# A change to a kernel

A Trainium2 kernel in raw Bass. Each change is traced through the code before it is run; then its result is given, and at the end why.

## The inputs

From the reference program:

~~~python
D_MODEL = 1024
BATCH = 1
SEQ = 512
DEPTH = 1
D_MIX = D_MODEL
D_MLSTM = D_MIX // 2
D_POOL = D_MIX - D_MLSTM
N_MLSTM_HEADS = 4
HEAD_DIM = D_MLSTM // N_MLSTM_HEADS
POOL_WINDOWS = (2, 4, 8, 16)
N_POOL_GROUPS = len(POOL_WINDOWS)
POOL_GROUP_DIM = D_POOL // N_POOL_GROUPS
N_DIRS = 2
N_GATE_COLS = N_DIRS * 2 * N_MLSTM_HEADS
D_IN_PROJ = 4 * D_MLSTM + N_GATE_COLS + D_POOL
D_FF = 4 * D_MODEL
CHUNK = 128
EPS = 1e-6
SSD_EXPAND = 2
D_INNER = SSD_EXPAND * D_MODEL
SSD_HEAD_DIM = 64
SSD_HEADS = D_INNER // SSD_HEAD_DIM
SSD_GROUPS = 4
SSD_HEADS_PER_GROUP = SSD_HEADS // SSD_GROUPS
SSD_STATE = 128
SSD_CONV = 4
SSD_CHUNK = 128
SSD_CONV_DIM = D_INNER + 2 * SSD_GROUPS * SSD_STATE
MLA_HEADS = 16
MLA_Q_LORA = 256
MLA_KV_LORA = 128
MLA_NOPE = 64
MLA_ROPE = 32
MLA_QK_DIM = MLA_NOPE + MLA_ROPE
MLA_V_DIM = 64
MLA_WIDTH = MLA_HEADS * MLA_V_DIM
ROPE_THETA = 10000.0
ATTN_Q_BLOCK = 128
D_FF_2 = 2816
FFN_CONV = 3
NORM_EPS = 1e-6
OFF_Z = D_INNER
def setup_inputs(seed=0):
    out = dict(first_inputs(seed))
    for name, value in second_inputs(seed + 1).items():
        if name != "x":
            out[name + "_2"] = value
    return out
def setup_inputs(seed=0):
    import zlib
    import numpy as np
    out = dict(_drawn_inputs(seed))
    spreads = {}
    factors = {'b_igate': 8.0,
     'g_head': 4.433,
     'norm_mix_g_2': 3.298,
     'conv_ssd_b_2': 4.123,
     'ssd_norm_g_2': 19.63,
     'q_a_norm_g_2': 8.0,
     'kv_a_norm_g_2': 8.0,
     'q_norm_g_2': 8.0,
     'k_norm_g_2': 8.0,
     'gate_b_2': 8.0,
     'norm_ffn_g_2': 11.54,
     'conv_ffn_b_2': 12.9,
     'd_skip_2': 42.096}
    for name, (base, spread) in spreads.items():
        noise = np.random.default_rng([zlib.crc32(name.encode()), seed]).standard_normal(out[name].shape)
        drawn = base * np.exp(spread * noise) if base else spread * noise
        out[name] = __import__('jax').numpy.asarray(drawn.astype(out[name].dtype))
    for name, factor in factors.items():
        out[name] = (out[name] * factor).astype(out[name].dtype)
    return out
~~~

## The kernel

This version passes the check below. Parts that the changes do not touch are left out, as marked.

~~~python
import numpy as np
import concourse.bass as bass
import concourse.mybir as mybir
P = 128
S = 512
D = 1024
KT = D // P
TOK = S // P
EPS = 1e-6
H1, DH = 4, 128
G1 = 36
WINDOWS = (2, 4, 8, 16)
SSD_H, SSD_P, SSD_G, XS_T, BC_T, TAPS = 32, 64, 4, 16, 8, 4
QH, QK, NOPE, ROPE, VD = 16, 96, 64, 32, 64
HU = 8
UP_T, TAPS_F = 22, 3
PAD = 8
SLAB = 16 * P
PHASES = [("q", 2), ("k", 2), ("v", 2), ("o", 2), ("u", 2), ("out", 4), ("ff1a", 8), ("ff2a", 8), ("ff1b", 8),
          ("ff2b", 8), ("misc", 2), ("xbc", 12), ("z", 8), ("gates", 8), ("ssd", 8), ("uq", 2), ("ukv", 2),
          ("mla", 4), ("wo", 4), ("upa", 16), ("downa", 8), ("upb", 6), ("downb", 4)]
WIDE = ("ff2a", "ff2b", "ssd", "downa")
OWN_BANKS = ("uq", "ukv")
SLAB0, SLABS, FREED, N_SLABS, _freed, _freed_wide = {}, {}, {}, 0, 0, 2
for _name, _n in PHASES:
    SLAB0[_name], SLABS[_name] = N_SLABS, _n
    N_SLABS += _n
    if _name in WIDE:
        FREED[_name], _freed_wide = _freed_wide, _freed_wide + _n
    elif _name not in OWN_BANKS:
        FREED[_name], _freed = _freed, _freed + 2 * _n
COLS, N_COLS = {}, 0
# ... lines 33 to 39 left out
def build(nc, x_d, slabs_d, ada_d, cols_d, gate_w_d, pool_w_d, consts_d, inv_d, rope_d, qkg_d, out_d):
    f32, f32r, bf16 = mybir.dt.float32, mybir.dt.float32r, mybir.dt.bfloat16
    ALU, ACT, AX = mybir.AluOpType, mybir.ActivationFunctionType, mybir.AxisListType
    base = (nc.sbuf_base + 31) // 32 * 32
    K = 1024
    def at(name, shape, dt, offset):
        return nc.alloc_sbuf_tensor_at(name, [P] + shape, dt, offset=base + offset)
# ... lines 47 to 51 left out
    h_hi, h_lo = h[:, 0:KT, :], h[:, KT:, :]
    A = 96 * K
    Z = A + 106 * K
    cols = at("cols", [N_COLS], f32, Z)
    consts = at("consts", [4, P], f32, Z + 1920)
    ident, keep_up, keep_low, causal = (consts[:, n, :] for n in range(4))
    mod = at("mod", [48], f32, Z + 3968)
    gain = at("gain", [16], f32, Z + 4160)
    small = at("small", [16], f32, Z + 4224)
    eps, c_act = small[:, 0:1], small[:, 8:16]
    mean = at("mean", [P], f32, Z + 4288)
    ones = at("ones", [P], f32, Z + 4800)
    kr_col = at("kr_col", [TOK, ROPE], f32, Z + 5312)
# ... lines 65 to 70 left out
    UW = S + 2 * PAD
# ... lines 72 to 98 left out
    xbc = at("xbc", [XS_T + BC_T, S], f32, A)
# ... lines 100 to 104 left out
    sm = at("sm", [1280], f32, A + 88 * K)
    p2 = at("p2", [2, 1280], f32, A + 93 * K)
    drow = at("drow", [4, S], f32, A + 88 * K)
    acum = at("acum", [S], f32, A + 103 * K)
    nac_col = at("nac_col", [TOK, SSD_H], f32, A + 105 * K)
    dt_col = at("dt_col", [TOK, SSD_H], f32, A + 105 * K + 512)
    rope = at("rope", [2, TOK, ROPE // 2], f32, A + 87 * K)
    qk_g = at("qk_g", [2, QK], f32, A + 104 * K)
    zt = at("zt", [2, S], f32, A + 88 * K)
    ys_hi = at("ys_hi", [XS_T, S], f32r, A + 56 * K)
    ys_lo = at("ys_lo", [XS_T, S], f32r, A)
    mix = at("mix", [8, S], f32, A + 32 * K)
    gm = at("gm", [8, S], f32, A + 88 * K)
    q2 = at("q2", [QH, S], f32, 64 * K)
    k2 = at("k2", [QH, S], f32, A)
# ... lines 120 to 123 left out
    tsq = at("tsq", [HU, QK], f32, A + 84 * K)
    trope = at("trope", [4, HU, ROPE // 2], f32, A + 54 * K)
    stat = at("stat", [3, HU], f32, A + 87 * K + 512)
    p3 = [at(f"p3_{n}", [1280], f32, A + (72, 48)[n] * K) for n in range(2)]
    pt = [at(f"pt_{n}", [1280], f32, A + (77, 82)[n] * K) for n in range(2)]
    mx = at("mx", [2, 3, TOK], f32, A + 87 * K + 640)
    mask16 = at("mask16", [2, P], bf16, A + 55 * K)
    att = at("att", [QH, S], f32r, 64 * K)
    ao = at("ao", [S], f32, A + 53 * K)
    mt = at("mt", [S], f32, A + 84 * K)
    mm_hi = at("mm_hi", [8, S], f32r, A)
    mm_lo = at("mm_lo", [8, S], f32r, A + 16 * K)
    sq_l = at("sq_l", [2, S], f32, A + 56 * K)
# ... lines 137 to 143 left out
    banks = [nc.alloc_psum_tensor(f"bank{n}", [P, S], f32) for n in range(8)]
    sems = {}
    def sem(name):
        if name not in sems:
            sems[name] = nc.alloc_semaphore(name)
        return sems[name]
    def col(name, n=0, first=0, rows=P):
        return cols[first:first + rows, bass.ds(COLS[name] + n, 1)]
    class Steps:
        def __init__(self, eng, name):
            self.eng, self.sem, self.n, self.turn, self.per = eng, sem(name), 0, 0, 0
        def __call__(self, ins):
            self.n += 1
            ins.then_inc(self.sem, 1)
            self.eng.wait_ge(self.sem, self.per * self.turn + self.n)
        def tell(self, ins, name, value):
            ins.then_inc(sem(name), 1)
            self.eng.wait_ge(sem(name), value)
        def loop(self, turn, per):
            self.turn, self.per, self.start = turn, per, self.n
        def end(self, turns):
            assert self.n - self.start == self.per, (self.n - self.start, self.per)
            self.n, self.turn, self.per = self.start + self.per * turns, 0, 0
    def spans(back):
        out, used = [], 0
        for j in range(TOK):
            lo, hi = (0, P * (j + 1)) if back else (P * j, S)
            out.append((j, lo, hi, used))
            used += hi - lo
        return out
    def beside():
        out, used = [], S
        for j in range(TOK - 1):
            lo = P * (j + 1)
            out.append((j, lo, S, used))
            used += S - lo
        return out
    block = nc.Block()
    with block:
        @block.sync
        def _(sp):
            sp.dma_start(cols[:], cols_d).then_inc(sem("cols_in"), 16)
            for k in range(0, KT, 4):
                sp.dma_start(x[:, k:k + 4, :], x_d[:, k:k + 4, :]).then_inc(sem("x_in"), 16)
            sp.dma_start(consts[:], consts_d).then_inc(sem("consts_in"), 16)
            sp.dma_start(gw[:], gate_w_d).then_inc(sem("gate_w_in"), 16)
            sp.dma_start(pool_w[:], pool_w_d).then_inc(sem("pool_w_in"), 16)
            for slot in range(2):
                sp.dma_start(raw[:, slot, :], slabs_d[slot, :, :]).then_inc(sem(f"raw_in{slot}"), 16)
            with sp.Fori(1, N_SLABS // 2) as i:
                for slot in range(2):
                    sp.wait_ge(sem("w_split"), 2 * i + slot - 1)
                    sp.dma_start(raw[:, slot, :], slabs_d[2 * i + slot, :, :]).then_inc(sem(f"raw_in{slot}"), 16)
            for m in range(KT):
# ... lines 198 to 201 left out
        def _(pool):
            def split(slot, nth):
                pool.tensor_tensor(w_hi[:, slot, :], raw[:, slot, :], ones[:, 0:1].to_broadcast([P, SLAB]),
                                   ALU.mult).then_inc(sem("w_head"), 1)
                pool.wait_ge(sem("w_head"), nth)
                pool.tensor_tensor(w_lo[:, slot, :], raw[:, slot, :], w_hi[:, slot, :].bitcast(f32),
                                   ALU.subtract).then_inc(sem("w_split"), 1)
# ... lines 209 to 215 left out
                    pool.wait_ge(sem("tile_done"), 4 * i + 2 * slot - 2)
                    pool.wait_ge(sem("w_split"), 2 * i + slot - 1)
                    split(slot, 2 * i + slot + 1)
        @block.scalar
        def _(act):
            do = Steps(act, "act_step")
            n_sq, n_root = 0, 0
            def fn(out, in_, f, **kw):
                return act.activation(out, in_, f, **kw)
            def tile_ready(name, t):
                act.wait_ge(sem("tile_done"), 2 * SLAB0[name] + t + 1)
            def free(ins, name, t):
                do.tell(ins, "bank_free", FREED[name] + t + 1)
            def squares(tiles, buf):
                nonlocal n_sq
                for tile in tiles:
                    if n_sq >= 2:
                        act.wait_ge(sem("sq_used"), n_sq - 1)
                    n_sq += 1
                    do.tell(fn(buf[:, (n_sq - 1) % 2, :], tile, ACT.Square), "sq_ready", n_sq)
            def root(buf, bank=7):
                nonlocal n_root
                act.wait_ge(sem("sq_used"), n_sq)
                if n_root:
                    act.wait_ge(sem("root_used"), n_root)
                n_root += 1
                do.tell(fn(buf[:], banks[bank][:], ACT.Sqrt, bias=eps), "root_ready", n_root)
            def norm():
                squares([x[:, k, :] for k in range(KT)], sq)
                root(rs)
            def heads(stage, shift=None):
                for k in range(KT):
                    n = KT * (stage - 1) + k + 1
                    act.wait_ge(sem("h_scaled"), n)
                    src = (t0, t1)[k % 2]
                    if shift is None:
                        do.tell(fn(h_hi[:, k, :], src[:], ACT.Copy), "h_head", n)
                    else:
                        do.tell(fn(h_hi[:, k, :], src[:], ACT.Identity, bias=mod[:, shift + k:shift + k + 1]), "h_head", n)
# ... lines 255 to 312 left out
                        act.wait_ge(sem("tile_done"), 4 * i + 2 * SLAB0[name] + t + 1)
# ... lines 314 to 332 left out
            with act.Fori(0, SLABS[name] // 2) as i:
                for t in range(4):
                    act.wait_ge(sem("tile_done"), 4 * i + 2 * SLAB0[name] + t + 1)
                    if t >= 2:
                        act.wait_ge(sem("conv_done"), 4 * i + t - 1)
# ... lines 338 to 342 left out
                    do.tell(fn(xbc[:, 4 * i + t, :], cacc[:, t % 2, :], ACT.Silu), "xbc_ready", 4 * i + t + 1)
            act.wait_ge(sem("dt_turned"), 1)
            for b, place in ((4, nac_col), (5, dt_col)):
                do(fn(place[:], banks[b][:, 0:P].rearrange("p (t g) -> p t g", t=TOK), ACT.Copy))
            do.tell(fn(kr_col[:], banks[6][:].rearrange("p (t g) -> p t g", t=TOK)[:, :, 64:64 + ROPE], ACT.Copy),
                    "dt_col_ready", 1)
            for hd in range(SSD_H):
                act.wait_ge(sem("diagonal_made"), hd + 1)
                e2 = p2[:, hd % 2, :]
                for j, lo, hi, used in beside():
                    do(fn(e2[:, used:used + hi - lo], banks[4 + hd % 2][:, lo:hi], ACT.Exp, bias=nac_col[:, j, hd:hd + 1]))
                do.tell(fn(e2[:, 0:S], e2[:, 0:S], ACT.Exp), "e2_made", hd + 1)
            act.wait_ge(sem("ys_made"), XS_T)
            name = "z"
            with act.Fori(0, SLABS[name] // 2) as i:
                for t in range(4):
                    act.wait_ge(sem("tile_done"), 4 * i + 2 * SLAB0[name] + t + 1)
                    if t >= 2:
                        act.wait_ge(sem("z_used"), 4 * i + t - 1)
                    else:
                        act.wait_ge(sem("z_used"), 4 * i)
                    do.tell(fn(zt[:, t % 2, :], banks[t % 2][:], ACT.Silu), "bank_free", 4 * i + FREED[name] + t + 1)
            act.wait_ge(sem("z_used"), XS_T)
            for g in range(SSD_G):
                squares([xbc[:, 4 * g + k, :] for k in range(4)], sq)
                root(rs)
            act.wait_ge(sem("root_used"), 8 + SSD_G)
            for t in range(16):
                tile_ready("gates", t)
# ... lines 372 to 380 left out
            def unit_in(n):
                keys, c, tok = n // 8, n // 4 % 2, n % 4
                if n % 2:
                    act.wait_ge(sem("tile_done"), 2 * (SLAB0["uq"] + n // 4) + n % 4 // 2 + 1)
                else:
                    act.wait_ge(sem("unit_done"), n // 2 + 1)
# ... lines 387 to 401 left out
            def unit_out(n):
                keys, c, tok = n // 8, n // 4 % 2, n % 4
                act.wait_ge(sem("heads_turned"), n + 1)
                for half in range(2):
                    h0 = 8 * c + 4 * half
                    ins = fn((k2 if keys else q2)[0:QK, h0:h0 + 4, P * tok:P * tok + P],
                             banks[4 + 2 * (n % 2) + half][0:QK, :].rearrange("p (h t) -> p h t", h=4), ACT.Copy)
                    if half:
                        do.tell(ins, "heads_ready", n + 1)
                    else:
                        do(ins)
# ... lines 413 to 449 left out
                            act.wait_ge(sem("tile_done"), 4 * i + 2 * SLAB0[name] + t + 1)
# ... lines 451 to 456 left out
        def _(dve):
            do = Steps(dve, "dve_step")
            n_root = 0
            n_x = 0
            def free(ins, name, t, which="bank_free"):
                do.tell(ins, which, FREED[name] + t + 1)
            def split(hi, lo, src):
                do(dve.tensor_copy(hi, src))
                return dve.tensor_tensor(lo, src, hi.bitcast(f32), ALU.subtract)
            def inverse_root(buf):
                nonlocal n_root
                n_root += 1
                dve.wait_ge(sem("root_ready"), n_root)
                do(dve.reciprocal(buf[:], buf[:]))
            def add_to_x(name, gate=None, wide=False):
                for m in range(KT):
                    s = SLAB0[name] + (m if wide else m // 2)
                    dve.wait_ge(sem("tile_done"), 2 * s + (2 if wide else m % 2 + 1))
                    bank = banks[(2 if wide else 0) + m % 2]
                    if gate is None:
                        ins = dve.tensor_tensor(x[:, m, :], bank[:], x[:, m, :], ALU.add)
                    else:
                        ins = dve.scalar_tensor_tensor(x[:, m, :], bank[:], mod[:, gate + m:gate + m + 1], x[:, m, :],
                                                       ALU.mult, ALU.add)
                    free(ins, name, m, "bank_free_wide" if wide else "bank_free")
            def told_x():
                nonlocal n_x
                n_x += 1
                do.tell(dve.tensor_copy(small[:, 2:3], small[:, 0:1]), "x_ready", n_x)
            def modulated(stage, scale, shift=None):
                inverse_root(rs)
                first = KT * (stage - 1)
                def scaled(k):
                    do.tell(dve.scalar_tensor_tensor((t0, t1)[k % 2][:], x[:, k, :], scale(k), rs[:], ALU.mult, ALU.mult),
                            "h_scaled", first + k + 1)
                scaled(0)
                for k in range(KT):
                    if k + 1 < KT:
                        scaled(k + 1)
                    dve.wait_ge(sem("h_head"), first + k + 1)
                    src, head = (t0, t1)[k % 2][:], h_hi[:, k, :].bitcast(f32)
                    if shift is None:
# ... lines 499 to 501 left out
                                                       ALU.add, ALU.subtract)
                    do.tell(ins, "h_ready", first + k + 1)
                do.tell(dve.tensor_copy(small[:, 2:3], small[:, 0:1]), "root_used", n_root)
            do(dve.memset(small[:], EPS))
            do(dve.memset(ones[:], 1.0))
            do.tell(dve.memset(mean[:], 1.0 / D), "set", 1)
            for n in range(2):
                do.tell(dve.memset(small[:, 3:4], 0.0), "bank_free_wide", n + 1)
            dve.wait_ge(sem("c_ready"), 1)
            for n in range(3 * KT):
                third, k = n // KT, n % KT
                dve.wait_ge(sem(f"ada_in{n % 6}"), 16 * (n // 6) + 16)
                acc = ada_acc[:, 2048 * third:2048 * third + 2048]
# ... lines 515 to 542 left out
            def scan(out, data0, data1, first, op0, op1, initial):
                rows_ = slice(first, first + H1)
                turn = slice(None, None, -1) if first else slice(None)
                do(dve.tensor_tensor_scan(out[rows_, turn], data0[rows_, turn], data1[rows_, turn], initial, op0, op1))
# ... lines 547 to 558 left out
            dve.wait_ge(sem("consts_in"), 16)
# ... lines 560 to 614 left out
                        dve.wait_ge(sem("bank_free"), 4 * i + FREED[up] + t + 1)
# ... lines 616 to 630 left out
            dve.wait_ge(sem("bank_free"), FREED["misc"] + 4)
# ... lines 632 to 647 left out
            with dve.Fori(0, SLABS["xbc"] // 2) as i:
                do.loop(i, 4 * (TAPS - 1))
                for t in range(4):
                    n = 4 * i + t
                    dve.wait_ge(sem("bank_free"), 4 * i + FREED["xbc"] + t + 1)
                    if t >= 2:
                        dve.wait_ge(sem("xbc_ready"), 4 * i + t - 1)
# ... lines 655 to 668 left out
                tok, quad = n // 4, n % 4
                dve.wait_ge(sem("xs_turned"), n + 1)
                scale = dt_col[:, tok, 8 * quad:8 * quad + 8].unsqueeze(2).to_broadcast([P, 8, SSD_P])
                do.tell(dve.tensor_tensor(xdt[:, tok, S * quad:S * quad + S].rearrange("p (h e) -> p h e", h=8),
                                          banks[n % 4][:].rearrange("p (h e) -> p h e", h=8), scale, ALU.mult),
                        "xdt_made", n + 1)
            def diagonal_exponents(hd):
                dve.wait_ge(sem("bc2_done"), hd + 1)
                if hd >= 2:
                    dve.wait_ge(sem("pv2_done"), hd - 1)
                for j in range(TOK):
                    part = slice(P * j, P * j + P)
                    ins = dve.tensor_scalar(p2[:, hd % 2, part], banks[4 + hd % 2][:, part], nac_col[:, j, hd:hd + 1], 0.0,
                                            ALU.add, ALU.min)
                    if j < TOK - 1:
                        do(ins)
                    else:
                        do.tell(ins, "diagonal_made", hd + 1)
            diagonal_exponents(0)
            for hd in range(SSD_H):
                g = hd // 8
                if hd % 8 == 0:
                    dve.wait_ge(sem("s2_done"), g + 1)
                    for j, lo, hi, used in beside():
                        do(dve.tensor_copy(sm[:, used:used + hi - lo], banks[j][:, lo:hi]))
                    for j in range(TOK):
                        part = slice(P * j, P * j + P)
                        ins = dve.tensor_tensor(sm[:, part], banks[j][:, part], keep_up, ALU.mult)
                        if j < TOK - 1:
                            do(ins)
                        else:
                            do.tell(ins, "sm_made", g + 1)
                if hd + 1 < SSD_H:
                    diagonal_exponents(hd + 1)
                dve.wait_ge(sem("e2_made"), hd + 1)
                do.tell(dve.tensor_tensor(p2[:, hd % 2, :], p2[:, hd % 2, :], sm[:], ALU.mult), "p2_made", hd + 1)
                if hd % 2:
                    pair = hd // 2
                    dve.wait_ge(sem("pv2_done"), hd + 1)
                    do.tell(dve.scalar_tensor_tensor(xbc[:, pair, :], xbc[:, pair, :], col("d_skip", pair),
                                                     banks[6 + pair % 2][:], ALU.mult, ALU.add), "ys_made", pair + 1)
            with dve.Fori(0, SLABS["z"] // 2) as i:
                for t in range(4):
                    dve.wait_ge(sem("bank_free"), 4 * i + FREED["z"] + t + 1)
                    place = xbc[:, 4 * i + t, :]
                    do.tell(dve.tensor_tensor(place, place, zt[:, t % 2, :], ALU.mult), "z_used", 4 * i + t + 1)
            do.tell(dve.memset(mean[:], 1.0 / (4 * P)), "mean_set", 3)
            for g in range(SSD_G):
                inverse_root(rs)
                for k in range(4 * g, 4 * g + 4):
                    do(dve.scalar_tensor_tensor(t1[:], xbc[:, k, :], col("ssd_g", k), rs[:], ALU.mult, ALU.mult))
                    ins = split(ys_hi[:, k, :], ys_lo[:, k, :], t1[:])
                    if k % 4 < 3:
                        do(ins)
                    else:
                        do.tell(ins, "root_used", n_root)
            dve.wait_ge(sem("bank_free"), FREED["gates"] + 16)
            for m in range(8):
                dve.wait_ge(sem("tile_done"), 2 * (SLAB0["ssd"] + m) + 2)
                do.tell(dve.tensor_tensor(mix[:, m, :], mix[:, m, :], banks[2 + m % 2][:], ALU.mult), "bank_free_wide",
                        FREED["ssd"] + m + 1)
# ... lines 730 to 749 left out
                cos, sin = (rope[:, s, tok, :].unsqueeze(1).to_broadcast([P, HU, ROPE // 2]) for s in range(2))
                first, second = tile[:, :, NOPE:NOPE + ROPE // 2], tile[:, :, NOPE + ROPE // 2:QK]
                for part, src, f in ((0, first, cos), (1, second, sin), (2, first, sin), (3, second, cos)):
                    do(dve.tensor_tensor(trope[:, part, :, :], src, f, ALU.mult))
                do(dve.tensor_tensor(first, trope[:, 0, :, :], trope[:, 1, :, :], ALU.subtract))
                do.tell(dve.tensor_tensor(second, trope[:, 2, :, :], trope[:, 3, :, :], ALU.add), "heads_scaled", n + 1)
            do(dve.tensor_copy(mask16[:, 0, :], ident))
            do.tell(dve.tensor_copy(mask16[:, 1, :], causal), "mask_made", 1)
            def maxima(hd):
                for i, lo, hi, used in spans(1):
                    dve.wait_ge(sem("s3_done"), TOK * hd + i + 1)
                    top, bias = (mx[:, hd % 2, n, i:i + 1] for n in range(2))
                    do(dve.tensor_reduce(top, banks[i][:, 0:hi], AX.X, ALU.max))
                    do.tell(dve.tensor_scalar(bias, top, -QK ** -0.5, None, ALU.mult), "max_made", TOK * hd + i + 1)
            maxima(0)
            for step in range(QH + 2):
# ... lines 766 to 774 left out
                if step >= 2 and step % 2:
                    pair = step // 2 - 1
                    dve.wait_ge(sem("pv3_done"), 2 * pair + 2)
                    do(dve.tensor_copy(ao[:], banks[7][:]))
                    do.tell(split(att[:, 2 * pair, :], att[:, 2 * pair + 1, :], ao[:]), "att_made", pair + 1)
            for m in range(8):
                dve.wait_ge(sem("tile_done"), 2 * SLAB0["mla"] + m + 1)
                free(dve.tensor_tensor(mt[:], gm[:, m, :], banks[m % 2][:], ALU.mult), "mla", m)
                do(dve.tensor_tensor(mix[:, m, :], mix[:, m, :], mt[:], ALU.add))
# ... lines 784 to 794 left out
                            dve.wait_ge(sem("bank_free"), 4 * i + FREED[up] + 2 * slot + m + 1)
# ... lines 796 to 816 left out
                dve.wait_ge(sem("tile_done"), 2 * SLAB0["downb"] + m + 1)
# ... lines 818 to 820 left out
        def _(pe):
            n_sq = 0
            def three(out, w, a, start, stop):
                pe.matmul(out, w[0], a[0], start=start, stop=False)
                pe.matmul(out, w[0], a[1], start=False, stop=False)
                return pe.matmul(out, w[1], a[0], start=False, stop=stop)
            def weights(slot, tile, n=1):
                part = slice(P * tile, P * (tile + n))
                return w_hi[:, slot, part], w_lo[:, slot, part]
            def product(name, hi, lo, kt=KT, gate=None):
                wide = name in WIDE
                bank0, which = (2, "bank_free_wide") if wide else (0, "bank_free")
                def turn(i):
                    for slot in range(2):
                        pe.wait_ge(sem("w_split"), 2 * i + SLAB0[name] + slot + 1)
                        for m in range(1 if wide else 2):
                            t = slot if wide else 2 * slot + m
                            per = 2 if wide else 4
                            before = FREED[name] + t - 1
                            if not isinstance(i, int) or before > 0:
                                pe.wait_ge(sem(which), per * i + before)
                            for k in range(kt):
                                last = three(banks[bank0 + t % 2][:], weights(slot, (16 if wide else KT) * m + k),
                                             (hi[:, k, :], lo[:, k, :]), k == 0, k == kt - 1)
                            last.then_inc(sem("tile_done"), 2 if wide else 1)
                if SLABS[name] == 2:
                    turn(0)
                else:
                    with pe.Fori(0, SLABS[name] // 2) as i:
                        turn(i)
            def sum_squares(n, buf, bank=7):
                nonlocal n_sq
                for k in range(n):
                    pe.wait_ge(sem("sq_ready"), n_sq + 1)
                    pe.matmul(banks[bank][:], mean[:], buf[:, n_sq % 2, :], start=k == 0, stop=k == n - 1)\
                      .then_inc(sem("sq_used"), 1)
                    n_sq += 1
            def norm(stage):
                sum_squares(KT, sq)
                pe.wait_ge(sem("h_ready"), KT * stage)
            def row(n, count):
                return ident[0:count, n:n + 1].to_broadcast([count, P])
# ... lines 863 to 876 left out
                pe.wait_ge(sem("w_split"), SLAB0["v"] + c + 1)
                for m in range(2):
                    pe.wait_ge(sem("bank_free"), FREED["v"] + 2 * c + m - 1)
# ... lines 880 to 884 left out
                    last.then_inc(sem("tile_done"), 1)
            product("o", h_hi, h_lo)
            product("u", h_hi, h_lo)
            pe.wait_ge(sem("consts_in"), 16)
# ... lines 889 to 892 left out
            pe.wait_ge(sem("bank_free"), FREED["u"] + 4)
# ... lines 894 to 939 left out
            for t in range(TOK):
# ... lines 941 to 943 left out
                last = pe.transpose(banks[6][:, P * t:P * t + P], mz[:, tok], ident)
            last.then_inc(sem("dt_turned"), 1)
            pe.wait_ge(sem("xbc_ready"), XS_T + BC_T)
            for n in range(TOK * 4):
                tok, quad = n // 4, n % 4
                if n >= 4:
                    pe.wait_ge(sem("xdt_made"), n - 3)
                for m in range(4):
                    last = pe.transpose(banks[n % 4][:, P * m:P * m + P], xbc[:, 4 * quad + m, P * tok:P * tok + P], ident)
                last.then_inc(sem("xs_turned"), 1)
            pe.wait_ge(sem("xdt_made"), TOK * 4)
            def running_sums(hd):
                if hd >= 2:
                    pe.wait_ge(sem("e2_made"), hd - 1)
                pe.matmul(banks[4 + hd % 2][:], row(hd, 32), acum[0:32, :], start=True, stop=True).then_inc(sem("bc2_done"), 1)
            running_sums(0)
            for hd in range(SSD_H):
                g, pair = hd // 8, hd // 2
                if hd % 8 == 0:
                    if g:
                        pe.wait_ge(sem("sm_made"), g)
                    for j, lo, hi, used in spans(0):
                        last = pe.matmul(banks[j][:, lo:hi], xbc[:, XS_T + g, P * j:P * j + P], xbc[:, XS_T + SSD_G + g, lo:hi],
                                         start=True, stop=True)
                    last.then_inc(sem("s2_done"), 1)
                if hd + 1 < SSD_H:
                    running_sums(hd + 1)
                pe.wait_ge(sem("p2_made"), hd + 1)
                if hd % 2 == 0 and pair >= 2:
                    pe.wait_ge(sem("ys_made"), pair - 1)
                out = banks[6 + pair % 2][64 * (hd % 2):64 * (hd % 2) + 64, :]
                blocks = [(j, P * j, P * j + P, P * j) for j in range(TOK)] + beside()
                for nth, (j, lo, hi, used) in enumerate(blocks):
                    last = pe.matmul(out[:, lo:hi], xdt[:, j, SSD_P * hd:SSD_P * hd + SSD_P], p2[:, hd % 2, used:used + hi - lo],
                                     start=nth == 0, stop=nth == len(blocks) - 1)
                last.then_inc(sem("pv2_done"), 1)
            product("z", h_hi, h_lo)
            pe.wait_ge(sem("mean_set"), 3)
            for g in range(SSD_G):
                sum_squares(4, sq)
            product("gates", h_hi, h_lo)
            pe.wait_ge(sem("root_used"), 8 + SSD_G)
            product("ssd", ys_hi, ys_lo, 16)
            pe.wait_ge(sem("mean_set"), 4)
            sum_squares(2, sq_l)
            pe.wait_ge(sem("mean_set"), 5)
            sum_squares(1, sq_l)
            pe.wait_ge(sem("qn_made"), 3)
            pe.wait_ge(sem("bank_free"), FREED["gates"] + 16)
            def unit(n):
                keys, tok, slot = n // 8, slice(P * (n % 4), P * (n % 4) + P), n // 4 % 2
                pe.wait_ge(sem("w_split"), SLAB0["uq"] + n // 4 + 1)
                if n >= 2:
                    pe.wait_ge(sem("unit_squared"), n - 1)
                width = S if keys else 4 * QK
                for half in range(2):
                    for k in range(1 if keys else 2):
                        first = (0 if keys else 2 * width * k) + width * half
                        kk = 2 if keys else k
                        last = three(banks[2 * (n % 2) + half][:, 0:width], (qn_hi[:, kk, tok], qn_lo[:, kk, tok]),
                                     (w_hi[:, slot, first:first + width], w_lo[:, slot, first:first + width]),
                                     k == 0, bool(keys) or k == 1)
                last.then_inc(sem("tile_done" if n % 2 else "unit_done"), 1)
            def turn_heads(n):
                pe.wait_ge(sem("heads_scaled"), n + 1)
                if n >= 2:
                    pe.wait_ge(sem("heads_ready"), n - 1)
                for hh in range(HU):
                    last = pe.transpose(banks[4 + 2 * (n % 2) + hh // 4][0:QK, P * (hh % 4):P * (hh % 4) + P],
                                        tt[:, n % 2, hh, :], ident)
                last.then_inc(sem("heads_turned"), 1)
            for n in range(16):
                unit(n)
# ... lines 1017 to 1019 left out
            pe.wait_ge(sem("heads_ready"), 16)
            def scores(hd):
                for i, lo, hi, used in spans(1):
                    if hd:
                        pe.wait_ge(sem("p3_made"), TOK * (hd - 1) + i + 1)
                    pe.matmul(banks[i][:, 0:hi], q2[0:QK, hd, P * i:P * i + P], k2[0:QK, hd, 0:hi], start=True, stop=False)
                    pe.matmul(banks[i][:, P * i:hi], mask16[:, 0, :], mask16[:, 1, :], start=False, stop=True)\
                      .then_inc(sem("s3_done"), 1)
            def turn_probabilities(hd):
                if hd:
                    pe.wait_ge(sem("pt_made"), hd)
                for i, lo, hi, used in spans(1):
                    pe.wait_ge(sem("p3_scaled"), TOK * hd + i + 1)
                    for j in range(i + 1):
                        bank, first = ((4, 0), (5, 0), (6, 0), (5, 384))[j]
                        last = pe.transpose(banks[bank][:, first + P * (i - j):first + P * (i - j) + P],
                                            p3[hd % 2][:, used + P * j:used + P * j + P], ident)
                last.then_inc(sem("p3_turned"), 1)
            def weighted_values(hd):
                pair = hd // 2
                pe.wait_ge(sem("pt_made"), hd + 1)
                if hd % 2 == 0 and pair:
                    pe.wait_ge(sem("att_made"), pair)
                out = banks[7][64 * (hd % 2):64 * (hd % 2) + 64, :]
                for j, lo, hi, used in spans(0):
                    last = pe.matmul(out[:, lo:hi], v2[:, j, VD * hd:VD * hd + VD], pt[hd % 2][:, used:used + hi - lo],
                                     start=j == 0, stop=j == TOK - 1)
                last.then_inc(sem("pv3_done"), 1)
            pe.wait_ge(sem("mask_made"), 1)
            for step in range(QH + 2):
                if step < QH:
# ... lines 1051 to 1067 left out
def kernel(**inputs):
# ... lines 1069 to 1072 left out
    def pairs(w):
        n = w.shape[1] // 256
        kt = w.shape[0] // P
        out = np.zeros((n, P, 2, KT, P), w.dtype)
        out[:, :, :, :kt] = w.reshape(kt, P, n, 2, P).transpose(2, 1, 3, 0, 4)
        return out.reshape(n, P, SLAB)
    def wides(w):
        return w.reshape(16, P, KT, P).transpose(2, 1, 0, 3).reshape(KT, P, SLAB)
    def tiles(a):
        return a.reshape(-1, P).T
# ... lines 1083 to 1114 left out
    def rows32(a):
        out = np.zeros((P, 1), a.dtype)
        out[0:32, 0] = a
        return out
# ... lines 1119 to 1125 left out
               "d_skip": tiles(np.repeat(one["d_skip_2"], SSD_P)), "ssd_g": tiles(one["ssd_norm_g_2"]),
# ... lines 1127 to 1131 left out
    at = np.arange(P)
# ... lines 1133 to 1146 left out
    drams = [nc.dram_tensor(name, a.shape, mybir.dt.from_np(a.dtype), kind="ExternalInput").ap() for name, a in arrays.items()]
    out = nc.dram_tensor("out", (P, KT, S), mybir.dt.float32, kind="ExternalOutput").ap()
# ... lines 1149 to 1152 left out
~~~

## The check

Each version is built for the chip and then run in the instruction-level simulator with its race detector on. The run must end, and the outputs must be finite and agree with the reference within bounds. A version can fail by a data race, a semaphore race, a deadlock, NaN or inf, wrong values, a read of memory that it has not written, or a refusal by the build. The simulator fills memory that was never written with NaN and refuses most reads of bytes that still belong to an earlier tile. The race detector takes semaphore waits and drains, with what follows from them, as order. Queue order serves between TensorE's matmuls and transposes, except in the row-tile case below; on another engine it does not order a compute instruction's write after an earlier compute instruction's read, whatever the distance. It also counts as data races, when nothing orders them, two engines on one PSUM bank and 32-partition quadrant, reads included; two matmuls from different row tiles of one tiling mode into one bank and quadrant; and two Pool instructions in which different Q7 cores both read or both write the same 16 partitions, the cores being counted from each operand's start partition. A wait on an engine's compute instruction covers its earlier compute instructions. Most reads of SBUF or PSUM bytes last written under another tensor's name are refused, padding included.

## Change 1, to the kernel above

~~~diff
--- before.py
+++ after.py
@@ -55,6 +55,9 @@
     cols = at("cols", [N_COLS], f32, Z)
     consts = at("consts", [4, P], f32, Z + 1920)
     ident, keep_up, keep_low, causal = (consts[:, n, :] for n in range(4))
+    mask16 = at("mask16", [2, P], bf16, Z + 1920 + 3 * 4 * P)
+    mask16_made = at("mask16_made", [2, P], bf16, A + 103 * K)
+    ident16, causal16 = mask16[:, 0, :], mask16[:, 1, :]
     mod = at("mod", [48], f32, Z + 3968)
     gain = at("gain", [16], f32, Z + 4160)
     small = at("small", [16], f32, Z + 4224)
@@ -110,7 +113,7 @@
     dt_col = at("dt_col", [TOK, SSD_H], f32, A + 105 * K + 512)
     rope = at("rope", [2, TOK, ROPE // 2], f32, A + 87 * K)
     qk_g = at("qk_g", [2, QK], f32, A + 104 * K)
-    zt = at("zt", [2, S], f32, A + 88 * K)
+    zt = at("zt", [S], f32, A + 54 * K)
     ys_hi = at("ys_hi", [XS_T, S], f32r, A + 56 * K)
     ys_lo = at("ys_lo", [XS_T, S], f32r, A)
     mix = at("mix", [8, S], f32, A + 32 * K)
@@ -127,7 +130,6 @@
     p3 = [at(f"p3_{n}", [1280], f32, A + (72, 48)[n] * K) for n in range(2)]
     pt = [at(f"pt_{n}", [1280], f32, A + (77, 82)[n] * K) for n in range(2)]
     mx = at("mx", [2, 3, TOK], f32, A + 87 * K + 640)
-    mask16 = at("mask16", [2, P], bf16, A + 55 * K)
     att = at("att", [QH, S], f32r, 64 * K)
     ao = at("ao", [S], f32, A + 53 * K)
     mt = at("mt", [S], f32, A + 84 * K)
@@ -171,13 +173,21 @@
             out.append((j, lo, hi, used))
             used += hi - lo
         return out
-    def beside():
-        out, used = [], S
-        for j in range(TOK - 1):
-            lo = P * (j + 1)
-            out.append((j, lo, S, used))
-            used += S - lo
+    def paired(back):
+        out, used = [], 0
+        for j in (1, 0, 2, 3) if back else (0, 1, 3, 2):
+            lo, hi = (0, P * (j + 1)) if back else (P * j, S)
+            out.append((j, lo, hi, used))
+            used += hi - lo
         return out
+    def diagonals(a, back):
+        first, wide = (P, a[:, 2 * P:]) if back else (7 * P, a[:, 0:8 * P])
+        wide = wide.rearrange("p (r c) -> p r c", r=2)
+        near = a[:, first:first + 2 * P].rearrange("p (r c) -> p r c", r=2)
+        far = wide[:, :, 3 * P:] if back else wide[:, :, 0:P]
+        return far, near
+    def score_place(j):
+        return ((1, 0), (2, 0), (3, 0), (3, 256))[j]
     block = nc.Block()
     with block:
         @block.sync
@@ -346,22 +356,26 @@
                 do(fn(place[:], banks[b][:, 0:P].rearrange("p (t g) -> p t g", t=TOK), ACT.Copy))
             do.tell(fn(kr_col[:], banks[6][:].rearrange("p (t g) -> p t g", t=TOK)[:, :, 64:64 + ROPE], ACT.Copy),
                     "dt_col_ready", 1)
+            def half_tanh(pair):
+                act.wait_ge(sem("tile_done"), 2 * SLAB0["z"] + pair + 1)
+                if pair:
+                    act.wait_ge(sem("z_used"), pair)
+                do.tell(fn(zt[:], banks[0][:], ACT.Tanh, scale=0.5), "z_tanh", pair + 1)
             for hd in range(SSD_H):
+                act.wait_ge(sem("bc2_done"), hd + 1)
+                if hd >= 2:
+                    act.wait_ge(sem("pv2_done"), hd - 1)
+                e2 = p2[:, hd % 2, :]
+                for j, lo, hi, used in paired(0):
+                    if j < TOK - 1:
+                        do(fn(e2[:, used + P:used + hi - lo], banks[4 + hd % 2][:, lo + P:hi], ACT.Exp, bias=nac_col[:, j, hd:hd + 1]))
                 act.wait_ge(sem("diagonal_made"), hd + 1)
-                e2 = p2[:, hd % 2, :]
-                for j, lo, hi, used in beside():
-                    do(fn(e2[:, used:used + hi - lo], banks[4 + hd % 2][:, lo:hi], ACT.Exp, bias=nac_col[:, j, hd:hd + 1]))
-                do.tell(fn(e2[:, 0:S], e2[:, 0:S], ACT.Exp), "e2_made", hd + 1)
-            act.wait_ge(sem("ys_made"), XS_T)
-            name = "z"
-            with act.Fori(0, SLABS[name] // 2) as i:
-                for t in range(4):
-                    act.wait_ge(sem("tile_done"), 4 * i + 2 * SLAB0[name] + t + 1)
-                    if t >= 2:
-                        act.wait_ge(sem("z_used"), 4 * i + t - 1)
-                    else:
-                        act.wait_ge(sem("z_used"), 4 * i)
-                    do.tell(fn(zt[:, t % 2, :], banks[t % 2][:], ACT.Silu), "bank_free", 4 * i + FREED[name] + t + 1)
+                two, two_more = diagonals(e2, 0)
+                do(fn(two, two, ACT.Exp))
+                do.tell(fn(two_more, two_more, ACT.Exp), "e2_made", hd + 1)
+                if hd % 2 == 0 and hd:
+                    half_tanh(hd // 2 - 1)
+            half_tanh(XS_T - 1)
             act.wait_ge(sem("z_used"), XS_T)
             for g in range(SSD_G):
                 squares([xbc[:, 4 * g + k, :] for k in range(4)], sq)
@@ -505,6 +519,10 @@
             do(dve.memset(small[:], EPS))
             do(dve.memset(ones[:], 1.0))
             do.tell(dve.memset(mean[:], 1.0 / D), "set", 1)
+            dve.wait_ge(sem("consts_in"), 16)
+            do(dve.tensor_copy(mask16_made[:, 0, :], ident))
+            do(dve.tensor_copy(mask16_made[:, 1, :], causal))
+            do.tell(dve.tensor_copy(mask16[:], mask16_made[:]), "mask_made", 1)
             for n in range(2):
                 do.tell(dve.memset(small[:, 3:4], 0.0), "bank_free_wide", n + 1)
             dve.wait_ge(sem("c_ready"), 1)
@@ -672,15 +690,22 @@
                 do.tell(dve.tensor_tensor(xdt[:, tok, S * quad:S * quad + S].rearrange("p (h e) -> p h e", h=8),
                                           banks[n % 4][:].rearrange("p (h e) -> p h e", h=8), scale, ALU.mult),
                         "xdt_made", n + 1)
+            def gated_pair(pair):
+                y = xbc[:, pair, :]
+                dve.wait_ge(sem("pv2_done"), 2 * pair + 2)
+                do.tell(dve.scalar_tensor_tensor(y, y, col("d_skip", pair), banks[6 + pair % 2][:], ALU.mult, ALU.add),
+                        "ys_made", pair + 1)
+                dve.wait_ge(sem("z_tanh"), pair + 1)
+                free(dve.scalar_tensor_tensor(zt[:], zt[:], 1.0, banks[0][:], ALU.add, ALU.mult), "z", pair)
+                do.tell(dve.scalar_tensor_tensor(y, zt[:], 0.5, y, ALU.mult, ALU.mult), "z_used", pair + 1)
             def diagonal_exponents(hd):
                 dve.wait_ge(sem("bc2_done"), hd + 1)
                 if hd >= 2:
                     dve.wait_ge(sem("pv2_done"), hd - 1)
-                for j in range(TOK):
-                    part = slice(P * j, P * j + P)
-                    ins = dve.tensor_scalar(p2[:, hd % 2, part], banks[4 + hd % 2][:, part], nac_col[:, j, hd:hd + 1], 0.0,
-                                            ALU.add, ALU.min)
-                    if j < TOK - 1:
+                for nth, (j, lo, hi, used) in enumerate(paired(0)):
+                    ins = dve.tensor_scalar(p2[:, hd % 2, used:used + P], banks[4 + hd % 2][:, lo:lo + P], nac_col[:, j, hd:hd + 1],
+                                            0.0, ALU.add, ALU.min)
+                    if nth < TOK - 1:
                         do(ins)
                     else:
                         do.tell(ins, "diagonal_made", hd + 1)
@@ -689,29 +714,20 @@
                 g = hd // 8
                 if hd % 8 == 0:
                     dve.wait_ge(sem("s2_done"), g + 1)
-                    for j, lo, hi, used in beside():
-                        do(dve.tensor_copy(sm[:, used:used + hi - lo], banks[j][:, lo:hi]))
-                    for j in range(TOK):
-                        part = slice(P * j, P * j + P)
-                        ins = dve.tensor_tensor(sm[:, part], banks[j][:, part], keep_up, ALU.mult)
-                        if j < TOK - 1:
-                            do(ins)
-                        else:
-                            do.tell(ins, "sm_made", g + 1)
+                    for j, lo, hi, used in paired(0):
+                        bank, first = score_place(j)
+                        do(dve.tensor_copy(sm[:, used:used + hi - lo], banks[bank][:, first:first + hi - lo]))
+                    two, two_more = diagonals(sm, 0)
+                    keep = keep_up.unsqueeze(1).to_broadcast([P, 2, P])
+                    do(dve.tensor_tensor(two, two, keep, ALU.mult))
+                    do.tell(dve.tensor_tensor(two_more, two_more, keep, ALU.mult), "sm_made", g + 1)
+                dve.wait_ge(sem("e2_made"), hd + 1)
+                do.tell(dve.tensor_tensor(p2[:, hd % 2, :], p2[:, hd % 2, :], sm[:], ALU.mult), "p2_made", hd + 1)
+                if hd % 2 == 0 and hd:
+                    gated_pair(hd // 2 - 1)
                 if hd + 1 < SSD_H:
                     diagonal_exponents(hd + 1)
-                dve.wait_ge(sem("e2_made"), hd + 1)
-                do.tell(dve.tensor_tensor(p2[:, hd % 2, :], p2[:, hd % 2, :], sm[:], ALU.mult), "p2_made", hd + 1)
-                if hd % 2:
-                    pair = hd // 2
-                    dve.wait_ge(sem("pv2_done"), hd + 1)
-                    do.tell(dve.scalar_tensor_tensor(xbc[:, pair, :], xbc[:, pair, :], col("d_skip", pair),
-                                                     banks[6 + pair % 2][:], ALU.mult, ALU.add), "ys_made", pair + 1)
-            with dve.Fori(0, SLABS["z"] // 2) as i:
-                for t in range(4):
-                    dve.wait_ge(sem("bank_free"), 4 * i + FREED["z"] + t + 1)
-                    place = xbc[:, 4 * i + t, :]
-                    do.tell(dve.tensor_tensor(place, place, zt[:, t % 2, :], ALU.mult), "z_used", 4 * i + t + 1)
+            gated_pair(XS_T - 1)
             do.tell(dve.memset(mean[:], 1.0 / (4 * P)), "mean_set", 3)
             for g in range(SSD_G):
                 inverse_root(rs)
@@ -753,8 +769,6 @@
                     do(dve.tensor_tensor(trope[:, part, :, :], src, f, ALU.mult))
                 do(dve.tensor_tensor(first, trope[:, 0, :, :], trope[:, 1, :, :], ALU.subtract))
                 do.tell(dve.tensor_tensor(second, trope[:, 2, :, :], trope[:, 3, :, :], ALU.add), "heads_scaled", n + 1)
-            do(dve.tensor_copy(mask16[:, 0, :], ident))
-            do.tell(dve.tensor_copy(mask16[:, 1, :], causal), "mask_made", 1)
             def maxima(hd):
                 for i, lo, hi, used in spans(1):
                     dve.wait_ge(sem("s3_done"), TOK * hd + i + 1)
@@ -953,34 +967,48 @@
                 last.then_inc(sem("xs_turned"), 1)
             pe.wait_ge(sem("xdt_made"), TOK * 4)
             def running_sums(hd):
+                bank = banks[4 + hd % 2]
                 if hd >= 2:
                     pe.wait_ge(sem("e2_made"), hd - 1)
-                pe.matmul(banks[4 + hd % 2][:], row(hd, 32), acum[0:32, :], start=True, stop=True).then_inc(sem("bc2_done"), 1)
+                pe.matmul(bank[:], row(hd, 32), acum[0:32, :], start=True, stop=True).then_inc(sem("bc2_done"), 1)
+            def group_scores(g):
+                if g:
+                    pe.wait_ge(sem("sm_made"), g)
+                for j, lo, hi, used in spans(0):
+                    bank, first = score_place(j)
+                    last = pe.matmul(banks[bank][:, first:first + hi - lo], xbc[:, XS_T + g, P * j:P * j + P],
+                                     xbc[:, XS_T + SSD_G + g, lo:hi], start=True, stop=True)
+                last.then_inc(sem("s2_done"), 1)
+            def z_tile(pair):
+                slab, m = SLAB0["z"] + pair // 2, pair % 2
+                pe.wait_ge(sem("w_split"), slab + 1)
+                if pair:
+                    pe.wait_ge(sem("bank_free"), FREED["z"] + pair)
+                for k in range(KT):
+                    last = three(banks[0][:], weights(slab % 2, KT * m + k), (h_hi[:, k, :], h_lo[:, k, :]), k == 0, k == KT - 1)
+                last.then_inc(sem("tile_done"), 1)
+            group_scores(0)
             running_sums(0)
             for hd in range(SSD_H):
-                g, pair = hd // 8, hd // 2
-                if hd % 8 == 0:
-                    if g:
-                        pe.wait_ge(sem("sm_made"), g)
-                    for j, lo, hi, used in spans(0):
-                        last = pe.matmul(banks[j][:, lo:hi], xbc[:, XS_T + g, P * j:P * j + P], xbc[:, XS_T + SSD_G + g, lo:hi],
-                                         start=True, stop=True)
-                    last.then_inc(sem("s2_done"), 1)
+                pair = hd // 2
                 if hd + 1 < SSD_H:
                     running_sums(hd + 1)
+                if hd % 2:
+                    z_tile(pair)
+                    if hd % 8 == 7 and hd + 1 < SSD_H:
+                        group_scores(hd // 8 + 1)
                 pe.wait_ge(sem("p2_made"), hd + 1)
                 if hd % 2 == 0 and pair >= 2:
                     pe.wait_ge(sem("ys_made"), pair - 1)
                 out = banks[6 + pair % 2][64 * (hd % 2):64 * (hd % 2) + 64, :]
-                blocks = [(j, P * j, P * j + P, P * j) for j in range(TOK)] + beside()
-                for nth, (j, lo, hi, used) in enumerate(blocks):
+                for nth, (j, lo, hi, used) in enumerate(paired(0)):
                     last = pe.matmul(out[:, lo:hi], xdt[:, j, SSD_P * hd:SSD_P * hd + SSD_P], p2[:, hd % 2, used:used + hi - lo],
-                                     start=nth == 0, stop=nth == len(blocks) - 1)
+                                     start=nth == 0, stop=nth == TOK - 1)
                 last.then_inc(sem("pv2_done"), 1)
-            product("z", h_hi, h_lo)
             pe.wait_ge(sem("mean_set"), 3)
             for g in range(SSD_G):
                 sum_squares(4, sq)
+            pe.wait_ge(sem("bank_free"), FREED["gates"])
             product("gates", h_hi, h_lo)
             pe.wait_ge(sem("root_used"), 8 + SSD_G)
             product("ssd", ys_hi, ys_lo, 16)
@@ -1023,7 +1051,7 @@
                     if hd:
                         pe.wait_ge(sem("p3_made"), TOK * (hd - 1) + i + 1)
                     pe.matmul(banks[i][:, 0:hi], q2[0:QK, hd, P * i:P * i + P], k2[0:QK, hd, 0:hi], start=True, stop=False)
-                    pe.matmul(banks[i][:, P * i:hi], mask16[:, 0, :], mask16[:, 1, :], start=False, stop=True)\
+                    pe.matmul(banks[i][:, P * i:hi], ident16, causal16, start=False, stop=True)\
                       .then_inc(sem("s3_done"), 1)
             def turn_probabilities(hd):
                 if hd:
~~~

### Trace

1. Hunks in order.
- `mask16` moves onto the bytes of `consts[:, 3, :]` (`causal`). `mask16_made` is new, at A+103K.
- `zt` becomes [S] at A+54K.
- The old `mask16` at A+55K goes.
- `beside` is replaced by `paired`, `diagonals` and `score_place`.
- ScalarE head loop: it now waits on `bc2_done` and `pv2_done`, runs the off-diagonal Exp from `banks[4 + hd % 2]`, and only then waits on `diagonal_made`. `half_tanh` reads bank 0 and tells `z_tanh`. The z loop goes.
- VectorE start: waits on `consts_in`, makes the mask copies, tells `mask_made`.
- VectorE: `gated_pair` is new, and `diagonal_exponents` uses `paired(0)`.
- VectorE head loop: `sm` is filled from banks 1, 2, 3, and `diagonal_exponents(hd + 1)` moves after `p2_made`.
- The late mask copies go.
- TensorE: `group_scores` and `z_tile` (bank 0) are new, `product("z")` goes, and a `bank_free` wait stands before gates.
- `scores` uses `ident16` and `causal16`.

2. Mask placement. `consts` starts at Z+1920 with rows of 512 bytes, so row 3 covers Z+3456 to Z+3968. `mask16` is 2×128×2 = 512 bytes at Z+1920+1536 = Z+3456, exactly that row, and ends where `mod` begins. Each copy sits under `do`, which waits for its completion, so the read of `causal` ends before `tensor_copy(mask16[:], mask16_made[:])` overwrites it. `mask16_made` is written under its own name before it is read, and `mask16` likewise before TensorE's `wait_ge(sem("mask_made"), 1)`. The printed lines hold no later read of `causal`. Lines 560 to 614 and 889 to 939 are left out, so other reads of `causal` and earlier users of A+103K cannot be checked.

3. Layout of `paired(0)`, as (j, lo, hi, used): (0, 0, 512, 0), (1, 128, 512, 512), (3, 384, 512, 896), (2, 256, 512, 1024). The total is 1280, the width of `p2` and `sm`. The diagonal blocks start at 0, 512, 896 and 1024. In `diagonals(a, 0)`, `first` = 896, so `near` = columns 896:1152, the blocks of j=3 and j=2. `wide` = 0:1024 in two rows of 512, and `far` takes 0:128 and 512:640, the blocks of j=0 and j=1. All four diagonals are covered once. ScalarE's off-diagonal writes are 128:512, 640:896 and 1152:1280, which fill the rest.

4. `score_place`: j=0 goes to bank 1 columns 0:512, j=1 to bank 2 columns 0:384, j=2 to bank 3 columns 0:256, j=3 to bank 3 columns 256:384. Each matmul has `start=True, stop=True`. The second start in bank 3 clears bits and leaves data, and nothing accumulates there afterwards. `group_scores(g)` waits on `sm_made` ≥ g, which follows VectorE's copies out of those banks. The value matmuls start with j=0 over 0:512 under `start=True`, and the other three add onto set bits.

5. Banks 4 and 5: who reads them, and in what order? In the passing version ScalarE began each head with `act.wait_ge(sem("diagonal_made"), hd + 1)`, so its Exp reads of `banks[4 + hd % 2]` came after all four VectorE reads. After the change the order is:
- TensorE: `running_sums(0)` writes `banks[4][:]` and raises `bc2_done` to 1.
- VectorE: `diagonal_exponents(0)` waits on `bc2_done` ≥ 1, skips the `pv2_done` wait since hd < 2, and reads `banks[4][:, 0:128]`, `[:, 128:256]`, `[:, 384:512]`, `[:, 256:384]`.
- ScalarE: hd=0 waits on `bc2_done` ≥ 1, skips `pv2_done`, and reads `banks[4][:, 128:512]`, `[:, 256:512]`, `[:, 384:512]`. The `diagonal_made` wait stands only after these three.

Both engines are released by the same increment. Does an earlier wait separate them? ScalarE's last waits before the loop are `dt_turned` and its own `dt_col_ready`. `bc2_done` carries TensorE's wait on `xdt_made` ≥ 16, which covers VectorE instructions before `diagonal_exponents(0)` and none inside it. VectorE waits on no ScalarE semaphore between `bc2_done` and its four reads, and its next ScalarE wait, `e2_made` ≥ 1, comes after them. Both sets of reads span all 128 partitions, so all four quadrants of bank 4 are shared. The Trainium skill, page "PSUM — Partial Sum Buffer", states that ScalarE and VectorE on one bank and quadrant collide even when both only read and even on disjoint columns. The check counts that pairing as a data race. The two streams of reads are unordered at hd=0.

6. Later trips. For hd=1, VectorE reads bank 5 after `p2_made` 1 and `bc2_done` ≥ 2. ScalarE reads bank 5 after its own `e2_made` 1 and `bc2_done` ≥ 2, with nothing from VectorE. For hd=9 both wait on `bc2_done` ≥ 10 and `pv2_done` ≥ 8. `pv2_done` 8 follows `p2_made` 8, which VectorE tells at hd=7, before `diagonal_exponents(8)` and well before `diagonal_exponents(9)`. For hd=31 the waits are `bc2_done` 32 and `pv2_done` 30, with the same gap. The conflict repeats on every head.

7. Bank 0 and `zt`. `z_tile(0)` writes bank 0 at hd=1, after `xdt_made` ≥ 16, which covers VectorE's earlier reads of bank 0. It raises `tile_done` to 2·SLAB0["z"]+1, the value `half_tanh(0)` waits for. VectorE reads bank 0 only after `z_tanh` ≥ 1, so the two readers are ordered here. `free(..., "z", 0)` brings `bank_free` to FREED["z"]+1, which `z_tile(1)` waits for. `half_tanh(1)` waits on `z_used` ≥ 1 before rewriting `zt`. Sixteen frees give FREED["z"]+16 = FREED["gates"], the new wait. The value (tanh(z/2)+1)·z·0.5 equals Silu(z). `zt` covers A+54K to A+56K, above the end of `xbc` at A+48K. The place of `xdt` is left out.

8. Is there a cycle? VectorE at hd=2 tells `p2_made` 3 and then needs `pv2_done` 2 and `z_tanh` 1. TensorE gives `tile_done` for pair 0 and `pv2_done` 2 at hd=1, needing `e2_made` 1, `w_split` for the first z slab and `p2_made` 2. ScalarE runs `half_tanh(0)` after `e2_made` 3, which needs `diagonal_made` 3, made in VectorE's hd=1 trip after `bc2_done` 3 and `pv2_done` 1. `z_tile(1)` at hd=3 needs the free from `gated_pair(0)`, already reachable. Slab s needs `tile_done` from slab s−2, which `z_tile` supplies two per slab. `group_scores(1)` at hd=7 needs `sm_made` 1, told at hd=0. Every wait traced has a producer ahead of it.

9. Weighing. Layouts, counts and the z path hold on the printed lines. The one fault shown is step 5: ScalarE's Exp reads and VectorE's `tensor_scalar` reads of bank 4 have no semaphore between them. This is a missing order in the program itself and does not depend on timing, and it is first met at hd=0. The overwritten `causal` row could only matter through unprinted lines. The run is expected to stop on a PSUM bank conflict counted as a data race.

Verdict before the run: it fails with a data race (chance of passing: 4 in 100).

### Result

The version failed with a data race.

~~~text
PsumBankConflict: PSUM bank conflict (core 0): Activation READ(bank4) and the earlier DVE READ(bank4) both use PSUM bank 4, partitions 0-31, and nothing orders them: the earlier instruction is DVE instruction #521 and engine Activation is only synchronized with DVE instructions through #520.
Prior Instruction I-3552 : DVE TensorScalarPtr wait:S[bc2_done]>=1 out=[dt.float32@p2_104_set:[[2560, 128], [1, 128]]] in=[dt.float32@bank4_set:[[512, 128], [1, 128]], dt.float32@nac_col_107_set:[[128, 128], [1, 1]], 0] op0=AluOpType.add reverse0=False op1=AluOpType.min reverse1=False apply_transpose=False is_tensor_scalar_addr=False is_scalar_tensor_tensor=False is_tensor_tensor_scan=False negate_second_output=False  update:S[dve_step]++1
Current Instruction I-879 : ACT Activation wait:S[bc2_done]>=1 out=[dt.float32@p2_104_set+128:[[2560, 128], [1, 384]]] in=[dt.float32@bank4_set+128:[[512, 128], [1, 384]], dt.float32@nac_col_107_set:[[128, 128], [1, 1]], 1, 0] func=ActivationFunctionType.Exp  update:S[act_step]++1
~~~

## Trying a fix

Step 5 found this fault: I-3552 is VectorE's first bank 4 read, `out` at column 0; I-879 is ScalarE's Exp into 128:512. Both wait only on `bc2_done` ≥ 1. ScalarE needs `diagonal_made` before its first Exp, for all heads; no other printed bank pair shows this slip.

~~~diff
--- before.py
+++ after.py
@@ -363,5 +363,5 @@
                 do.tell(fn(zt[:], banks[0][:], ACT.Tanh, scale=0.5), "z_tanh", pair + 1)
             for hd in range(SSD_H):
-                act.wait_ge(sem("bc2_done"), hd + 1)
+                act.wait_ge(sem("diagonal_made"), hd + 1)
                 if hd >= 2:
                     act.wait_ge(sem("pv2_done"), hd - 1)
@@ -370,5 +370,4 @@
                     if j < TOK - 1:
                         do(fn(e2[:, used + P:used + hi - lo], banks[4 + hd % 2][:, lo + P:hi], ACT.Exp, bias=nac_col[:, j, hd:hd + 1]))
-                act.wait_ge(sem("diagonal_made"), hd + 1)
                 two, two_more = diagonals(e2, 0)
                 do(fn(two, two, ACT.Exp))
~~~

`diagonal_made` hd+1 follows all four VectorE reads, and VectorE's own `bc2_done` wait carries the matmul's order to ScalarE. Nothing was told between the old and new place of the wait, so no cycle appears. Heads alternate between banks 4 and 5, so `diagonal_exponents(hd + 1)` stays apart. The remaining risk is a fault hidden until now, chiefly the bytes of `zt` at A+54K or of `mask16_made`, whose neighbours rest on left-out lines. A pass is likely. Chance of passing: 84 in 100.

The patched version passed the check.

The run confirms that the early `diagonal_made` wait removes the race and that the `zt` and `mask16_made` risks did not come true in the check; the patched version was not run on a chip. It cures the fault and gives up the early start of ScalarE's off-diagonal Exp, which can no longer run beside or ahead of VectorE's reads of the same bank; the rest of the change stays. The `pv2_done` wait kept beside it adds no order, since VectorE's own wait already brings it.

## Why change 1 failed

The rule comes from the check and from the Trainium skill, page "PSUM — Partial Sum Buffer": two engines that access one bank and quadrant at the same time collide, even on disjoint columns and even when both only read, and the check counts such a pair as a race where nothing orders it. The earlier kernel had both reads, kept apart by the `diagonal_made` wait at the head of the trip; the change moved that wait below ScalarE's off-diagonal reads. By the same page a chip would be harmed when the reads overlap: a collision error and wrong data read (not run).

The trace in hindsight. Step 5 decided it. Steps 2 and 7 left points open on left-out lines: other reads of `causal`, earlier users of the bytes under `mask16_made`, and the place of `xdt`. The patched version keeps the mask placement and `zt` unchanged, so those doubts are settled for the check. The repeats of the conflict on later heads in step 6 were not shown by a run; the message reports the first head.

To carry over. When a wait is moved later to overlap ScalarE with VectorE, list the PSUM banks each reads in the freed window: two engines released by one TensorE increment onto one bank and quadrant conflict, even on disjoint columns and even when both only read, unless semaphore waits order one access after the other.
